# A change to a kernel

A Trainium2 kernel in Tile for eight cores. Each change is traced through the code before it is run; then its result is given, and at the end why.

## The inputs

From the reference program:

~~~python
D_MODEL = 1024
BATCH = 1
SEQ = 256
DEPTH = 2
D_FF = 2816
CONV_K = 4
SSM_EXPAND = 2
SSM_INNER = SSM_EXPAND * D_MODEL
SSM_HEAD_DIM = 64
SSM_HEADS = SSM_INNER // SSM_HEAD_DIM
SSM_GROUPS = 4
SSM_STATE = 128
SSM_CONV_DIM = SSM_INNER + 2 * SSM_GROUPS * SSM_STATE
SSM_CHUNK = 128
DN_HEADS = 8
DN_HEAD_K = 128
DN_HEAD_V = 128
DN_K_DIM = DN_HEADS * DN_HEAD_K
DN_V_DIM = DN_HEADS * DN_HEAD_V
DN_CONV_DIM = 2 * DN_K_DIM + DN_V_DIM
DN_CHUNK = 64
IN_SPLIT_SIZES = (SSM_INNER, SSM_CONV_DIM, SSM_HEADS,
                  DN_CONV_DIM, DN_V_DIM, DN_HEADS, DN_HEADS,
                  D_MODEL, D_MODEL)
IN_DIM = sum(IN_SPLIT_SIZES)
EPS = 1e-6
kernel_name = "hybrid_ssd_gdn_macaron_trunk"
_drawn_inputs = setup_float32
def setup_float32(seed: int = 0) -> dict:
    key = jax.random.key(0)
    k = jax.random.split(key, 23)
    f32 = jnp.float32
    def dense(kk, shape, fan_in):
        return jax.random.normal(kk, shape, f32) * fan_in ** -0.5
    def gain(kk, shape):
        return 1.0 + 0.02 * jax.random.normal(kk, shape, f32)
    def dt_bias(kk, shape):
        u = jax.random.uniform(kk, shape, f32)
        dt = jnp.exp(u * (math.log(0.1) - math.log(1e-3)) + math.log(1e-3))
        return dt + jnp.log(-jnp.expm1(-dt))
    def a_log(kk, shape):
        return jnp.log(jax.random.uniform(kk, shape, f32, 1.0, 16.0))
    L = DEPTH
    return {
        "x": jax.random.normal(k[0], (BATCH, SEQ, D_MODEL), f32),
        "ffn1_norm": gain(k[1], (L, D_MODEL)),
        "ffn1_w_in": dense(k[2], (L, D_MODEL, 2 * D_FF), D_MODEL),
        "ffn1_w_out": dense(k[3], (L, D_FF, D_MODEL), D_FF),
        "mix_norm": gain(k[4], (L, D_MODEL)),
        "w_in": dense(k[5], (L, D_MODEL, IN_DIM), D_MODEL),
        "ssm_conv_w": dense(k[6], (L, CONV_K, SSM_CONV_DIM), CONV_K),
        "ssm_conv_b": 0.02 * jax.random.normal(k[7], (L, SSM_CONV_DIM), f32),
        "ssm_dt_bias": dt_bias(k[8], (L, SSM_HEADS)),
        "ssm_a_log": a_log(k[9], (L, SSM_HEADS)),
        "ssm_d": 1.0 + 0.1 * jax.random.normal(k[10], (L, SSM_HEADS), f32),
        "ssm_norm": gain(k[11], (L, SSM_INNER)),
        "ssm_w_branch": dense(k[12], (L, SSM_INNER, D_MODEL), SSM_INNER),
        "dn_conv_w": dense(k[13], (L, CONV_K, DN_CONV_DIM), CONV_K),
        "dn_dt_bias": dt_bias(k[14], (L, DN_HEADS)),
        "dn_a_log": a_log(k[15], (L, DN_HEADS)),
        "dn_norm": gain(k[16], (L, DN_HEAD_V)),
        "dn_w_branch": dense(k[17], (L, DN_V_DIM, D_MODEL), DN_V_DIM),
        "w_out": dense(k[18], (L, D_MODEL, D_MODEL), D_MODEL),
        "ffn2_norm": gain(k[19], (L, D_MODEL)),
        "ffn2_w_in": dense(k[20], (L, D_MODEL, 2 * D_FF), D_MODEL),
        "ffn2_w_out": dense(k[21], (L, D_FF, D_MODEL), D_FF),
        "final_norm": gain(k[22], (D_MODEL,)),
    }
def setup_float32(seed=0):
    import zlib
    import numpy as np
    out = dict(_drawn_inputs(seed))
    spreads = {}
    factors = {'ffn1_norm': 3.879,
     'ssm_conv_b': 2.948,
     'ssm_norm': 17.561,
     'dn_norm': 29.208,
     'ffn2_norm': 5.748,
     'final_norm': 7.957}
    for name, (base, spread) in spreads.items():
        noise = np.random.default_rng([zlib.crc32(name.encode()), seed]).standard_normal(out[name].shape)
        drawn = base * np.exp(spread * noise) if base else spread * noise
        out[name] = __import__('jax').numpy.asarray(drawn.astype(out[name].dtype))
    for name, factor in factors.items():
        out[name] = (out[name] * factor).astype(out[name].dtype)
    return out
def setup_inputs():
    return {k: jnp.asarray(v).astype(jnp.bfloat16) for k, v in setup_float32(0).items()}
~~~

## The kernel

This version passes the check below. Parts that the changes do not touch are left out, as marked.

~~~python
import numpy as np
import ml_dtypes
from concourse import mybir
import concourse.bass as bass
AF = mybir.ActivationFunctionType
ALU = mybir.AluOpType
AX = mybir.AxisListType
BF = mybir.dt.bfloat16
F32 = mybir.dt.float32
C8 = ("core_a", "core_b", "hbm")
GROUPS = [list(range(8))]
L = 2
EPS = 1e-6
def input_shard_spec():
    return {
        "ffn1_w_out": (None, C8, None),
        "ffn2_w_out": (None, C8, None),
        "ssm_dt_bias": (None, C8),
        "ssm_a_log": (None, C8),
        "ssm_d": (None, C8),
        "dn_dt_bias": (None, C8),
        "dn_a_log": (None, C8),
# ... lines 23 to 48 left out
ENG = mybir.EngineType
TICK = 8192 / 2.4
class Ham:
    def __init__(self):
        self.tick, self.cols, self.streak = 0, 0, 0
    def add(self, t, cols):
        k = int((t + 8700) / TICK)
        while self.tick < k:
            self.streak = self.streak + 1 if self.cols >= 3060 else 0
            self.cols = 0
            self.tick += 1
        self.cols += cols
        cyc = (1 / 1.2, 1 / 2.4, 1 / 1.95)[min(self.streak, 2)]
        return max(25, cols * cyc)
HOP = {"PE": 180, "DVE": 90, "ACT": 90, "POOL": 100, "SP": 0}
class Op:
    __slots__ = ("eng", "cost", "lat", "dma", "fn", "deps", "order", "tail", "bias", "nd", "succ", "ready", "start", "end", "key", "load", "gate", "inst", "send", "slack", "cols", "warm", "bank")
class Rec:
    def __init__(self, tc):
        self.tc, self.nc = tc, tc.nc
        self.ops, self.w, self.r, self.touch, self.tags = [], {}, {}, {}, {}
        self.bias = 0
        self.last_sp = None
        self.streams = {}
    def alloc(self, tag, bufs, tile):
        self.tags.setdefault((tag, bufs), []).append(tile.name)
        return tile
    @staticmethod
    def span(ap):
        n = ap.tensor.name
        if n.startswith("bank"):
            return n, 0, 1 << 30
        pairs = list(ap.ap)
        ps = pairs[0][0]
        lo = ap.offset % ps if ps else 0
        return n, lo, lo + 1 + sum((c - 1) * st for st, c in pairs[1:])
    def add(self, eng, cost, reads, writes, fn, lat=0, dma=None, after=()):
        op = Op()
        op.eng, op.cost, op.fn, op.lat, op.dma, op.bias = eng, cost, fn, lat, dma, self.bias
        op.deps, op.order = set(after), set()
        op.load, op.gate, op.inst, op.send, op.cols, op.warm = False, None, None, False, 0, 0
        i = len(self.ops)
        for ap in reads:
            n, lo, hi = self.span(ap)
            op.deps.update(j for a, b, j in self.w.get(n, ()) if a < hi and lo < b)
        for ap in writes:
            n, lo, hi = self.span(ap)
            op.deps.update(j for a, b, j in self.w.get(n, ()) if a < hi and lo < b)
            op.deps.update(j for a, b, j in self.r.get(n, ()) if a < hi and lo < b)
        for ap in reads:
            n, lo, hi = self.span(ap)
            self.r.setdefault(n, []).append((lo, hi, i))
            self.touch.setdefault(n, []).append(i)
        for ap in writes:
            n, lo, hi = self.span(ap)
            if not n.startswith("bank"):
                self.w[n] = [t for t in self.w.get(n, ()) if not (lo <= t[0] and t[1] <= hi)]
                self.r[n] = [t for t in self.r.get(n, ()) if not (lo <= t[0] and t[1] <= hi)]
            self.w.setdefault(n, []).append((lo, hi, i))
            self.touch.setdefault(n, []).append(i)
        op.deps.discard(i)
        if eng == "SP":
            if self.last_sp is not None:
                op.order.add(self.last_sp)
            self.last_sp = i
        self.ops.append(op)
        return i
    def place(self):
        ops = self.ops
        for (tag, bufs), names in self.tags.items():
            names = [n for n in names if n in self.touch]
            for k, n in enumerate(names):
# ... lines 121 to 226 left out
    def issue(self, placed):
        ops = self.ops
        with self.tc.manual_schedule(engines={ENG.PE, ENG.DVE, ENG.Activation, ENG.Pool, ENG.SP}):
            for i in placed:
# ... lines 231 to 236 left out
                if ops[i].gate is not None:
                    self.tc.add_manual_dep(ops[i].inst, ops[ops[i].gate].inst.name, mybir.DependencyInfo(
                        mybir.DependencyClass.Sync, mybir.DependencyReason.DATA), reason="behind the send")
class RecEng:
    WR = ("out", "accum_out")
    def __init__(self, rec, eng, real):
        self.rec, self.eng, self.real = rec, eng, real
# ... lines 244 to 254 left out
            psum = any(v.tensor.name.startswith("bank") for v in aps.values())
# ... lines 256 to 273 left out
    def __init__(self, rec):
        nc = rec.nc
        self.vector = RecEng(rec, "DVE", nc.vector)
        self.scalar = RecEng(rec, "ACT", nc.scalar)
        self.gpsimd = RecEng(rec, "POOL", nc.gpsimd)
        self.inline_tensor = nc.inline_tensor
        self.real = nc
class Bank:
    def __init__(self, K, tile, tag, f32):
        self.K, self.tile, self.first = K, tile, True
        self.tag, self.f32, self.used = tag, f32, 0
    def __getitem__(self, key):
        return self.tile[key]
    def mm(self, out, lhsT, rhs, stop=False):
        K = self.K
        start, self.first = self.first, False
        n = out.free_size()
        cost = max(25, 0.56 * n) * (4 if rhs.dtype == F32 else 1)
        i = K.rec.add("PE", cost, [lhsT, rhs], [out], lambda: K.rnc.tensor.matmul(
            out, lhsT=lhsT, rhs=rhs, start=start, stop=stop, skip_group_check=True))
        K.rec.ops[i].cols = n * (4 if rhs.dtype == F32 else 1)
        K.rec.ops[i].bank = self
        self.used = max(self.used, out.offset % 512 + n)
    def tr(self, out, in_, ident):
        self.first = False
        i = self.K.rec.add("PE", 70, [in_, ident], [out], lambda: self.K.rnc.tensor.transpose(out, in_, ident))
        self.K.rec.ops[i].cols = 128
        self.K.rec.ops[i].bank = self
class Kern:
    STOP = None
    DOUBLE = {"PQ", "YX", "Wn", "macc", "rstd1", "sqd", "h0", "h1", "ss0", "ss1"}
    def __init__(self, tc, ins, outs, wp, cp, ap, ap1, pp, pd):
        self.rec = Rec(tc)
        self.rnc, rnc = tc.nc, RecNC(self.rec)
        self.hf = 0
        self.pd = pd
        self.tc, self.nc, self.ins, self.out = tc, rnc, ins, outs[0]
        self.wp, self.cp, self.ap, self.ap1, self.pp = wp, cp, ap, ap1, pp
    def bank(self, shape=(128, 512), dt=F32, kind="P"):
        pool = self.pp if kind == "P" else self.pd
        tag = f"{kind}{self.hf}"
        return Bank(self, self.rec.alloc(tag, 2, pool.tile(list(shape), dt, name="bank", tag=tag)), tag, dt == F32)
    def warm(self):
        for b in self.rec.live.values():
            if b.f32 and b.used <= 384:
                self.rnc.tensor.matmul(b.tile[:, 384:512], lhsT=self.onesb[:], rhs=self.onesb[:], start=False, stop=False, skip_group_check=True)
                return
    def t(self, shape, dt, name):
        pool = self.ap if name in self.DOUBLE else self.ap1
        tag = f"{name}_{self.hf}"
        return self.rec.alloc(tag, 2 if pool is self.ap else 1, pool.tile(list(shape), dt, name=name, tag=tag))
    @property
    def hf(self):
        return self._hf
    @hf.setter
    def hf(self, v):
        self._hf = v
        self.rec.bias = 2500 * (1 - v)
    def dma(self, out, in_, dur=None, eng="SP"):
        if dur is None:
            nb = in_.free_size() * in_.shape[0] * (4 if in_.dtype == F32 else 2)
            run = 1
            for st, c in reversed(list(in_.ap)):
                if st != run:
                    break
                run *= c
            run *= 4 if in_.dtype == F32 else 2
            dur = max(10, nb / 335.0 * max(1.0, 512.0 / run) if run >= 64 else nb / run * 0.45)
        sb = [v for v in (in_,) if self.is_sb(v)], [v for v in (out,) if self.is_sb(v)]
        q = self.rnc.sync if eng == "SP" else self.rnc.gpsimd
        return self.rec.add(eng, 380 if eng == "SP" else 500, sb[0], sb[1], lambda: q.dma_start(out=out, in_=in_), lat=900, dma=dur)
    def is_sb(self, ap):
        return ap.tensor.name not in self.ext
    def load_x(self):
        nc, ins, cp = self.nc, self.ins, self.cp
        self.x = cp.tile([128, 2, 1024], BF, name="x")
        self.nrm0 = cp.tile([8, 128], BF, name="nrm0")
        self.ncol0 = cp.tile([128, 8], F32, name="ncol0")
        self.xo = cp.tile([128, 2, 128], BF, name="xo")
        self.cb = cp.tile([128, 8, 128], BF, name="cb")
# ... lines 354 to 359 left out
        def later(i):
            if i == 2:
                self.dma(out=self.x[:, 1, :], in_=ins["x"][0, 128:256, :])
            if i == 6:
                self.dma(out=self.xo[:], in_=ins["x"][0].rearrange("(a p) f -> p a f", p=128)[:, :, bass.ds(pid * 128, 128)])
                self.dma(out=self.cb[:, 1:8, :].rearrange("p a b -> p (a b)"), in_=tcb[:, 128:1024])
        self.load_ffn(0, "ffn1", later)
        self.epsc = cp.tile([128, 1], F32, name="epsc")
        nc.vector.memset(self.epsc[:], EPS)
        self.onesb = cp.tile([128, 128], BF, name="onesb")
        nc.vector.memset(self.onesb[:], 1.0)
        self.one_f = cp.tile([128, 1], F32, name="one_f")
        nc.vector.memset(self.one_f[:], 1.0)
        self.ident = self.cb[:, 0, :]
# ... lines 374 to 380 left out
    def alloc_weights(self):
# ... lines 382 to 384 left out
        for n in ("ffn1", "ffn2"):
            f[n + "g"] = wp.tile([128, 8, 384], BF, name=f"{n}g")
            f[n + "u"] = wp.tile([128, 8, 384], BF, name=f"{n}u")
            f[n + "o"] = wp.tile([128, 3, 1024], BF, name=f"{n}o")
# ... lines 389 to 393 left out
        w["bs"] = wp.tile([128, 16, 128], BF, name="wbs")
        w["bd"] = wp.tile([128, 8, 128], BF, name="wbd")
        w["o"] = wp.tile([128, 8, 128], BF, name="wo")
        self.rec.bias = 0
        for l in range(L):
            w = dict(f)
            w["c"] = [wp.tile([128, 8, 256], BF, name=f"wx{l}")] + [
                wp.tile([128, 8, 128], BF, name=f"w{s}{l}") for s in ("B", "C", "q", "k", "v", "zd", "gd")]
            w["zg"] = wp.tile([128, 8, 384], BF, name=f"wzg{l}")
            w["sm"] = wp.tile([128, 8, 6], BF, name=f"wsm{l}")
            self.W.append(w)
    def wdma(self, out, in_):
        op = self.rec.ops[self.dma(out=out, in_=in_)]
        op.load, op.slack = True, self.slack
        if self.behind is not None:
            op.order.add(self.behind)
    def load_ffn(self, l, f, hook=lambda i: None):
        nc, ins, w, pid = self.nc, self.ins, self.W[l], self.pid
# ... lines 412 to 423 left out
    def load_mix(self, l):
        nc, ins, w, pid = self.nc, self.ins, self.W[l], self.pid
        src = ins["w_in"][l].rearrange("(k p) f -> p k f", p=128)
        grp = self.grp
        def ld(dst, off, n):
            step = 8 if l or n < 128 else 4
            for k in range(0, 8, step):
                self.wdma(dst[:, k:k + step, :], src[:, k:k + step, bass.ds(off, n)])
# ... lines 432 to 436 left out
    def load_mix1(self, l):
        src, w, pid, grp = self.ins["w_in"][l].rearrange("(k p) f -> p k f", p=128), self.W[l], self.pid, self.grp
        def ld(dst, off, n):
            step = 8 if l or n < 128 else 4
            for k in range(0, 8, step):
                self.wdma(dst[:, k:k + step, :], src[:, k:k + step, bass.ds(off, n)])
# ... lines 443 to 449 left out
    def load_mix2(self, l):
        nc, ins, w = self.nc, self.ins, self.W[l]
        self.wdma(w["bs"][:].rearrange("p (c t) f -> p c t f", t=2), ins["ssm_w_branch"][l].rearrange("(c p t) f -> p c t f", p=128, t=2))
        self.wdma(w["bd"][:], ins["dn_w_branch"][l].rearrange("(k p) f -> p k f", p=128))
        self.wdma(w["o"][:], ins["w_out"][l].rearrange("(k p) f -> p k f", p=128))
    def load_params(self):
        nc, ins, cp, pid, grp = self.nc, self.ins, self.cp, self.pid_a, self.grp_a
        self.rows = rows = cp.tile([56, 128], BF, name="prows")
        self.norm = norm = cp.tile([16, 128], BF, name="pnorm")
        nc.vector.memset(norm[:], 0.0)
        self.nrow = nrow = cp.tile([2, 256], BF, name="nrow")
        self.brow = cp.tile([128, L, 512], BF, name="brow")
        nc.vector.memset(self.brow[:], 0.0)
        self.srow = srow = cp.tile([1, L, 16], BF, name="srow")
        nc.vector.memset(srow[:], 0.0)
        def q(out, in_):
            self.dma(out=out, in_=in_, eng="POOL", dur=12)
        q(norm[0:2, :], ins["mix_norm"][:, :])
        q(norm[2:4, :], ins["ffn2_norm"][:, :])
        q(norm[4:6, :], ins["ffn1_norm"][:, bass.ds(pid * 128, 128)])
        q(norm[6:8, :], ins["dn_norm"][:, :])
        q(norm[12:13, :], ins["final_norm"][:].unsqueeze(0))
        cw = ins["ssm_conv_w"].rearrange("l k c -> (l k) c")
        dw = ins["dn_conv_w"].rearrange("l k c -> (l k) c")
        q(rows[0:16, :], cw[:, bass.ds(pid * 256, 256)].rearrange("r (t c) -> t r c", t=2))
        q(rows[16:32, :], cw[:, 2048:3072].rearrange("r (t c) -> t r c", t=2)[:, :, bass.ds(grp * 128, 128)])
        q(rows[32:56, :], dw.rearrange("r (t c) -> t r c", t=3)[:, :, bass.ds(pid * 128, 128)])
        q(nrow[:, :], ins["ssm_norm"][:, :])
        q(srow[:, :, 0:4], ins["ssm_dt_bias"][:, :].unsqueeze(0))
        q(srow[:, :, 4:5], ins["dn_dt_bias"][:, :].unsqueeze(0))
        q(srow[:, :, 6:10], ins["ssm_a_log"][:, :].unsqueeze(0))
        q(srow[:, :, 10:11], ins["dn_a_log"][:, :].unsqueeze(0))
        q(srow[:, :, 11:15], ins["ssm_d"][:, :].unsqueeze(0))
        cbias = ins["ssm_conv_b"][:, :].unsqueeze(0)
        q(self.brow[0:1, :, 0:256], cbias[:, :, bass.ds(pid * 256, 256)])
        q(self.brow[0:1, :, 256:384], cbias[:, :, bass.ds(grp * 128 + 2048, 128)])
        q(self.brow[0:1, :, 384:512], cbias[:, :, bass.ds(grp * 128 + 2560, 128)])
    def prep_norms(self):
        nc, cp = self.nc, self.cp
        self.onesc = cp.tile([128, 1], BF, name="onesc")
        nc.vector.memset(self.onesc[:], 1.0)
        self.hf = 1
        b = self.bank((128, 1024), BF, kind="D")
        b.tr(b[:, 0:16], self.norm[:], self.ident[0:16, 0:16])
        self.pcol = cp.tile([128, 16], F32, name="pcol")
        nc.vector.tensor_copy(out=self.pcol[:], in_=b[:, 0:16])
    def prep_params(self):
        nc, cp, rows, nrow, srow = self.nc, self.cp, self.rows, self.nrow, self.srow
        self.hf = 1
        self.onesr = cp.tile([1, 128], BF, name="onesr")
        nc.vector.memset(self.onesr[:], 1.0)
        b = self.bank((128, 1024), BF, kind="D")
        b.tr(b[:, 0:56], rows[:], self.ident[0:56, 0:56])
        for t in range(2):
            b.tr(b[:, 56 + 2 * t:58 + 2 * t], nrow[:, t::2], self.ident[0:2, 0:2])
        self.pcb = cp.tile([128, 56], BF, name="pcb")
        nc.vector.tensor_copy(out=self.pcb[:], in_=b[:, 0:56])
        self.nsc = cp.tile([128, 4], F32, name="nsc")
        nc.vector.tensor_copy(out=self.nsc[:], in_=b[:, 56:60])
        b = self.bank(kind="D")
        b.mm(b[:, 0:32], self.onesr[:], srow[:].rearrange("p a b -> p (a b)"), stop=True)
        self.sb = cp.tile([128, L, 16], F32, name="sbc")
        nc.vector.tensor_copy(out=self.sb[:].rearrange("p a b -> p (a b)"), in_=b[:, 0:32])
        self.nega = cp.tile([128, L, 5], F32, name="nega")
        nc.scalar.activation(out=self.nega[:], in_=self.sb[:, :, 6:11], func=AF.Exp)
        nc.vector.tensor_scalar(out=self.nega[:], in0=self.nega[:], scalar1=-1.0, scalar2=None, op0=ALU.mult)
        self.diag, self.dI = {}, {}
    def make_diag(self, l):
        nc, cp = self.nc, self.cp
        if True:
            if l == 0:
                self.diag_t = cp.tile([128, 7, 4, 128], BF, name="diag"), cp.tile([128, 4, 128], BF, name="dI")
            d, e = self.diag_t
            for t in (4, 5, 6, 0, 1, 2, 3):
                eng = nc.vector if t > 3 and not l else nc.gpsimd
                c = 8 * t + 4 * l
                eng.tensor_mul(out=d[:, t, :, :], in0=self.ident.unsqueeze(1).broadcast_to([128, 4, 128]),
                                     in1=self.pcb[:, c:c + 4].unsqueeze(2).broadcast_to([128, 4, 128]))
            nc.gpsimd.tensor_mul(out=e[:], in0=self.ident.unsqueeze(1).broadcast_to([128, 4, 128]),
                                 in1=self.sb[:, l, 11:15].unsqueeze(2).broadcast_to([128, 4, 128]))
            self.diag[l] = d
            self.dI[l] = e
    def xbuf(self, shape, name, hf):
        key = f"{name}{hf}"
        if key not in self.bufs:
            self.bufs[key] = self.cp.tile(list(shape), BF, name=f"x_{key}")
        return self.bufs[key]
    def exchange(self, hf, dst, src, st, **kw):
        slot = self.slots
        self.slots += 1
        def go():
            cc = self.cc
            inc = cc.remote_dma_broadcast_einops(dst, src, remote_sem=cc.sems[slot], **kw)
            return cc.wait_inc(cc.sems[slot], inc, acquire=[dst])
        nb = dst.free_size() * 128 * 2
        i = self.rec.add("POOL", 130, [src], [dst], go, lat=300, dma=nb / 360.0)
        self.rec.ops[i].send = True
        self.sent = i
    def gather(self, hf, dst, src, st="s"):
        self.exchange(hf, dst, src, st, repeat="R p f -> S p R f")
    def alltoall(self, hf, dst, src):
        self.exchange(hf, dst, src, "s", rearrange="R p S f -> S p R f")
    def rstd(self, ss, n, cnt=1):
        nc = self.nc
        lg = self.t([128, cnt], F32, f"lg{cnt}")
        nc.scalar.activation(out=lg[:], in_=ss, func=AF.Ln, scale=1.0 / n, bias=self.epsc[:])
        r = self.t([128, cnt], F32, f"rstd{cnt}")
        nc.scalar.activation(out=r[:], in_=lg[:], func=AF.Exp, scale=-0.5)
        return r
    def inv1p(self, e):
        n = e.shape[-1] if len(e.shape) == 2 else e.shape[1] * e.shape[2]
        f = self.t([128, 512], F32, "lnf")
        v = f[:, 0:n] if len(e.shape) == 2 else f[:, 0:n].rearrange("p (a b) -> p a b", a=e.shape[1])
        self.nc.scalar.activation(out=v, in_=e, func=AF.Ln, bias=self.one_f[:])
        self.nc.scalar.activation(out=e, in_=v, func=AF.Exp, scale=-1.0)
    def hilo(self, x, n, name):
        nc = self.nc
        p = self.t([128, 2, n], BF, name)
        nc.vector.tensor_copy(out=p[:, 0, :], in_=x[:])
        nc.vector.tensor_sub(out=p[:, 1, :], in0=x[:], in1=p[:, 0, :])
        return p
    def rowbc(self, r, hf):
        self.hf = hf
        b = self.bank(kind="D")
        p = self.hilo(r, 1, "rhl")
        for i in range(2):
            b.mm(b[:, 0:128], p[:, i, 0:1].broadcast_to([128, 128]), self.ident, stop=(i == 1))
        R = self.t([128, 128], F32, f"R{hf}")
        self.nc.scalar.activation(out=R[:], in_=b[:, 0:128], func=AF.Copy)
        return R
    def stage0(self, hf):
        self.hf = hf
        nc = self.nc
        sq = self.t([128, 1024], BF, "lnf")
        ss = self.t([128, 1], F32, f"ss0{hf}")
# ... lines 585 to 590 left out
        hT = self.xbuf([128, 8, 130], "hT", hf)
        for q in range(2):
            b = self.bank((128, 1024), BF)
            for k in range(4):
                b.tr(b[:, k * 128:(k + 1) * 128], self.x[:, hf, (4 * q + k) * 128:(4 * q + k + 1) * 128], self.ident)
            nc.vector.tensor_mul(out=hT[:, 4 * q:4 * q + 4, 0:128], in0=b[:, 0:512].rearrange("p (k t) -> p k t", k=4),
                                 in1=self.ncol0[:, 4 * q:4 * q + 4].unsqueeze(2).broadcast_to([128, 4, 128]))
        R = self.rowbc(r, hf)
        b = self.bank((128, 1024), BF, kind="D")
        b.tr(b[:, 0:128], self.xo[:, hf, :], self.ident)
        h = self.t([128, 128], F32, f"h{hf}")
        nc.vector.tensor_copy(out=h[:], in_=b[:, 0:128])
        return dict(hT=hT, r=r, R=R, h=h)
    def hsend(self, hf, h, col, final=False):
        self.hf = hf
        nc = self.nc
        pay = self.t([128, 130], BF, f"pay{hf}")
        w = self.pcol[:, col:col + 1]
        if final:
            hw = self.t([128, 128], BF, "hwf")
            nc.vector.tensor_scalar(out=hw[:], in0=h[:], scalar1=w, scalar2=None, op0=ALU.mult)
            b = self.bank((128, 1024), BF)
            b.tr(b[:, 0:128], hw[:], self.ident)
            nc.vector.tensor_copy(out=pay[:, 0:128], in_=b[:, 0:128])
        else:
            nc.vector.tensor_scalar(out=pay[:, 0:128], in0=h[:], scalar1=w, scalar2=None, op0=ALU.mult)
        sq = self.t([128, 128], BF, f"hsq{hf}")
        nc.scalar.activation(out=sq[:], in_=h[:], func=AF.Square)
        b = self.bank()
        b.mm(b[:, 0:1], sq[:], self.onesc[:], stop=True)
        nc.vector.tensor_copy(out=pay[:, 128:129], in_=b[:, 0:1])
        nc.vector.tensor_sub(out=pay[:, 129:130], in0=b[:, 0:1], in1=pay[:, 128:129])
        hT = self.xbuf([128, 8, 130], "hT", hf)
        self.gather(hf, hT[:], pay[:])
        ss = self.t([128, 1], F32, f"ss{hf}")
        nc.vector.tensor_reduce(out=ss[:], in_=hT[:, :, 128:130], axis=AX.XY, op=ALU.add)
        r = self.rstd(ss[:], 1024)
        d = dict(hT=hT, r=r, h=h)
        if not final:
            d["R"] = self.rowbc(r, hf)
        return d
    def ffn(self, l, f, hf, st):
        self.hf = hf
        nc, w = self.nc, self.W[l]
        hT, R, Rb = st["hT"], st["R"], st["R"]
        g, u = self.bank(), self.bank()
        for b, wt in ((g, w[f + "g"]), (u, w[f + "u"])):
            for m in range(3):
                for k in range(8):
                    b.mm(b[:, m * 128:(m + 1) * 128], wt[:, k, m * 128:(m + 1) * 128], hT[:, k, 0:128], stop=(m == 2 and k == 7))
        v3 = lambda b: b[:, 0:384].rearrange("p (m t) -> p m t", m=3)
        G = self.t([128, 3, 128], BF, "fG")
        nc.vector.tensor_mul(out=G[:], in0=v3(g), in1=R[:].unsqueeze(1).broadcast_to([128, 3, 128]))
        Gc = self.t([128, 3, 128], BF, "fC")
        nc.vector.tensor_scalar(out=Gc[:], in0=G[:], scalar1=-80.0, scalar2=None, op0=ALU.max)
        E = self.t([128, 3, 128], BF, "fE")
        nc.scalar.activation(out=E[:], in_=Gc[:], func=AF.Exp, scale=-1.0)
        GR = self.t([128, 3, 128], BF, "fS")
        nc.vector.tensor_mul(out=GR[:], in0=G[:], in1=Rb[:].unsqueeze(1).broadcast_to([128, 3, 128]))
        P = self.t([128, 3, 128], BF, "fP")
        nc.vector.tensor_mul(out=P[:], in0=v3(u), in1=GR[:])
        H = self.t([128, 3, 128], BF, "fH")
        self.inv1p(E[:])
        nc.vector.tensor_mul(out=H[:], in0=P[:], in1=E[:])
        pay = self.t([128, 8, 128], BF, f"rsp{hf}")
        q0 = 0
        for q, nm in enumerate((4, 4)):
            o = self.bank(kind="D")
            for m in range(nm):
                for k in range(3):
                    o.mm(o[:, m * 128:(m + 1) * 128], w[f + "o"][:, k, (q0 + m) * 128:(q0 + m + 1) * 128], H[:, k, :], stop=(m == nm - 1 and k == 2))
            dst = pay[:, q0:q0 + nm, :].rearrange("p m t -> p (m t)")
            q0 += nm
            if q % 2 == 0:
                nc.scalar.activation(out=dst, in_=o[:, 0:nm * 128], func=AF.Copy)
            else:
                nc.vector.tensor_copy(out=dst, in_=o[:, 0:nm * 128])
        rec = self.xbuf([128, 8, 128], "rsr", hf)
        self.alltoall(hf, rec[:], pay[:])
        s = self.bank()
        for r_ in range(8):
# ... lines 672 to 674 left out
        return h
    def proj(self, l, hf, st, tiles, kind):
        b = self.bank(kind=kind)
        for i, (wt, o) in enumerate(tiles):
            for k in range(8):
                b.mm(b[:, i * 128:(i + 1) * 128], wt[:, k, o:o + 128], st["hT"][:, k, 0:128], stop=(i == len(tiles) - 1 and k == 7))
        return b
    def evac_raw(self, b, n, raw, R, hf, carry, name):
        nc = self.nc
        nc.vector.tensor_mul(out=raw[:, :, 3:131], in0=b[:, 0:n * 128].rearrange("p (m t) -> p m t", m=n),
                             in1=R[:].unsqueeze(1).broadcast_to([128, n, 128]))
        if hf == 0:
            nc.gpsimd.memset(raw[:, :, 0:3], 0.0)
            carry[name] = raw
        else:
            nc.gpsimd.tensor_copy(out=raw[:, :, 0:3], in_=carry[name][:, :, 128:131])
    def silu(self, b, n, name):
        nc = self.nc
        T = self.t([128, n], BF, "cT%d" % n)
        nc.scalar.activation(out=T[:], in_=b[:, 0:n], func=AF.Exp, scale=-1.0)
        self.inv1p(T[:])
        S = self.t([128, n], BF, name)
        nc.vector.tensor_mul(out=S[:], in0=b[:, 0:n], in1=T[:])
        return S
    def mix_a(self, l, hf, st, carry):
        self.hf = hf
# ... lines 701 to 712 left out
        self.hf = hf
# ... lines 714 to 749 left out
        c.update(beta=beta, sp=sp, la=la, nac=nac, dec=dec, dte=dte, eac=eac)
    def mix_x(self, l, hf, st, c, carry):
        self.hf = hf
# ... lines 753 to 777 left out
    def mix_z(self, l, hf, st, c):
        self.hf = hf
# ... lines 780 to 785 left out
        TZ = self.t([128, 384], BF, "TZ")
# ... lines 787 to 790 left out
        c.update(TZ=TZ, sz=sz)
    def mix_zd(self, l, hf, st, c):
        self.hf = hf
# ... lines 794 to 799 left out
        Td = self.t([128, 256], BF, "Td")
        nc.scalar.activation(out=Td[:], in_=zd[:], func=AF.Exp, scale=-1.0)
        self.inv1p(Td[:])
        szd = self.t([128, 128], BF, "szd")
        nc.vector.tensor_mul(out=szd[:], in0=zd[:, 0:128], in1=Td[:, 0:128])
        c.update(szd=szd, gd=Td)
    def mix_y(self, l, hf, st, c, carry):
        self.hf = hf
        nc = self.nc
        yg, ssy = self.ssd(l, hf, c["xB"], c["BC"], c["sp"], c["dte"], c["eac"], c["dec"], c["sz"], st["r"], carry)
        py = self.t([128, 258], BF, "ypay")
        bT = self.bank((128, 1024), BF)
        for t in range(2):
            bT.tr(bT[:, t * 128:(t + 1) * 128], yg[:, t::2], self.ident)
        for t in range(2):
            i = 2 * t + l
            nc.vector.tensor_scalar(out=py[:, t * 128:(t + 1) * 128], in0=bT[:, t * 128:(t + 1) * 128],
                                    scalar1=self.nsc[:, i:i + 1], scalar2=None, op0=ALU.mult)
        nc.vector.tensor_copy(out=py[:, 256:257], in_=ssy[:])
        nc.vector.tensor_sub(out=py[:, 257:258], in0=ssy[:], in1=py[:, 256:257])
        yv = self.xbuf([128, 8, 258], "yv", hf)
        self.gather(hf, yv[:], py[:], "t")
        c["yv"] = yv
    def mix_o(self, l, hf, st, c, bo):
        self.hf = hf
        nc = self.nc
        sq = self.t([128, 128], BF, "osq")
        nc.scalar.activation(out=sq[:], in_=bo[:, 0:128], func=AF.Square)
        bs = self.bank(kind="D")
        bs.mm(bs[:, 0:128], self.onesb, sq[:], stop=True)
        ro = self.rstd(bs[:, 0:128], 128.0, 128)
        gz = self.t([128, 128], F32, "gz")
        nc.vector.tensor_mul(out=gz[:], in0=ro[:], in1=c["szd"][:])
        pd = self.t([128, 128], BF, "dpay")
        nc.vector.scalar_tensor_tensor(out=pd[:], in0=bo[:, 0:128], scalar=self.pcol[:, 6 + l:7 + l], in1=gz[:], op0=ALU.mult, op1=ALU.mult)
        dv = self.xbuf([128, 8, 128], "dv", hf)
        self.gather(hf, dv[:], pd[:])
        c["dv"] = dv
# ... lines 838 to 840 left out
        for hf in range(2):
# ... lines 842 to 844 left out
        for hf in range(2):
# ... lines 846 to 851 left out
    def ssd(self, l, hf, xB, BC, dtx, dte, eac, dec, sz, r, carry):
        nc = self.nc
        bcb = self.bank()
        bcb.mm(bcb[:, 0:128], BC[:, 0:128], BC[:, 128:256], stop=True)
        cbs = self.t([128, 128], BF, "cbs")
        nc.scalar.activation(out=cbs[:], in_=bcb[:, 0:128], func=AF.Copy)
        Mt = self.t([128, 4, 128], BF, "Mt")
        nc.vector.tensor_mul(out=Mt[:], in0=dec[:, 0:4, :], in1=cbs[:].unsqueeze(1).broadcast_to([128, 4, 128]))
        xdt = self.t([128, 4, 64], BF, "xdt")
        x4 = xB[:, 0:256].rearrange("p (h d) -> p h d", h=4)
        bc4 = lambda a: a.unsqueeze(2).broadcast_to([128, 4, 64])
        nc.vector.tensor_mul(out=xdt[:], in0=x4, in1=bc4(dtx[:, 0:4]))
        by = self.bank()
        for h in range(4):
            o = by[:, h * 64:(h + 1) * 64]
            by.mm(o, Mt[:, h, :], xdt[:, h, :])
            by.mm(o, self.dI[l][:, h, :], xB[:, h * 64:(h + 1) * 64], stop=(hf == 0 and h == 3))
        if hf == 0:
            xde = self.t([128, 4, 64], BF, "xde")
            nc.vector.tensor_mul(out=xde[:], in0=xdt[:], in1=bc4(dte[:, 0:4]))
            bs = self.bank()
            bs.mm(bs[:, 0:256], xB[:, 256:384], xde[:].rearrange("p h d -> p (h d)"), stop=True)
            S0 = self.t([128, 256], BF, "S0")
            nc.scalar.activation(out=S0[:], in_=bs[:, 0:256], func=AF.Copy)
            carry["S0"] = S0
        else:
            bo = self.bank()
            bo.mm(bo[:, 0:256], BC[:, 128:256], carry["S0"][:], stop=True)
            yo = self.t([128, 4, 64], BF, "yo")
            nc.vector.tensor_mul(out=yo[:], in0=bo[:, 0:256].rearrange("p (h d) -> p h d", h=4), in1=bc4(eac[:, 0:4]))
            by.mm(by[:, 0:256], self.ident, yo[:].rearrange("p h d -> p (h d)"), stop=True)
        yg = self.t([128, 256], BF, f"yg{hf}")
        nc.vector.scalar_tensor_tensor(out=yg[:], in0=by[:, 0:256], scalar=r[:, 0:1], in1=sz[:, 0:256], op0=ALU.mult, op1=ALU.mult)
        sq = self.t([128, 256], BF, "ysq")
        ssy = self.t([128, 1], F32, f"ssy{hf}")
        nc.scalar.activation(out=sq[:], in_=yg[:], func=AF.Square, accum_out=ssy[:])
        return yg, ssy
    def deltanet(self, l, hf, c, carry):
        self.hf = hf
        nc, qkv, beta, dte, eac, dec = self.nc, c["qkv"], c["beta"], c["dte"], c["eac"], c["dec"]
        sqd = self.t([128, 128], BF, "sqd")
        ss = self.t([128, 2], F32, "ssqk")
# ... lines 894 to 914 left out
        PQ = self.t([128, 2, 128], BF, "PQ")
# ... lines 916 to 919 left out
        YX = self.t([128, 2, 128], BF, "YX")
        nc.vector.tensor_sub(out=YX[:], in0=self.ident2, in1=PQ[:])
        fl = lambda a: a.rearrange("p a b -> p (a b)")
        def square(PQ, full):
            b = self.bank(kind="D")
            b.mm(b[:, 0:128], PQ[:, 1, :], PQ[:, 0, :], stop=not full)
            if full:
                b.mm(b[:, 128:256], PQ[:, 0, :], PQ[:, 1, :], stop=True)
            n = 256 if full else 128
            PQ = self.t([128, 2, 128], BF, "PQ")
            nc.vector.tensor_copy(out=fl(PQ[:])[:, 0:n], in_=b[:, 0:n])
            return PQ
        def apply(PQ, YX, full=True):
            n = 256 if full else 128
            b = self.bank(kind="D")
            b.mm(b[:, 0:n], self.ident, fl(YX[:])[:, 0:n])
            b.mm(b[:, 0:128], YX[:, 1, :], PQ[:, 0, :], stop=not full)
            if full:
                b.mm(b[:, 128:256], PQ[:, 0, :], YX[:, 1, :], stop=True)
            YX = self.t([128, 2, 128], BF, "YX")
            nc.scalar.activation(out=fl(YX[:])[:, 0:n], in_=b[:, 0:n], func=AF.Copy)
            return YX
        for lev in range(3):
            PQ = square(PQ, lev < 2)
            YX = apply(PQ, YX)
# ... lines 945 to 947 left out
        PQ = self.t([128, 2, 128], BF, "PQ")
        nc.scalar.activation(out=fl(PQ[:]), in_=b[:, 0:256], func=AF.Copy, scale=-1.0)
        for lev in range(3):
            if lev:
                PQ = square(PQ, lev < 2)
            YX = apply(PQ, YX, lev < 2)
# ... lines 954 to 968 left out
        if hf == 0:
# ... lines 970 to 975 left out
            carry["Sd"] = Sd
        bo = self.bank(kind="D")
        bo.mm(bo[:, 0:128], vn[:], A2[:, 1, :], stop=(hf == 0))
        if hf == 1:
            bo.mm(bo[:, 0:128], qe[:], self.ident, stop=True)
        return bo
    def merge(self, l, hf, mx, st):
        self.hf = hf
        nc, w, yv = self.nc, self.W[l], mx["yv"]
        ssg = self.t([128, 4], F32, "ssg")
        nc.vector.tensor_reduce(out=ssg[:], in_=yv[:, :, 256:258].rearrange("p (g c) o -> p g c o", c=2), axis=AX.XY, op=ALU.add)
        rg = self.rstd(ssg[:], 512.0, 4)
        bs = self.bank()
        for c in range(8):
            for t in range(2):
                kt = 2 * c + t
                bs.mm(bs[:, (c // 2) * 128:(c // 2 + 1) * 128], yv[:, c, t * 128:(t + 1) * 128], w["bs"][:, kt, :], stop=(kt == 15))
        acc = None
        for g in range(4):
# ... lines 995 to 1012 left out
        pay = self.t([128, 128], BF, f"mpay{hf}")
# ... lines 1014 to 1022 left out
    def finish(self, hf, st):
        self.hf = hf
        nc = self.nc
        o = self.t([128, 8, 128], BF, "lnf")
        nc.vector.tensor_scalar(out=o[:], in0=st["hT"][:, :, 0:128], scalar1=st["r"][:, 0:1], scalar2=None, op0=ALU.mult)
        self.dma(out=self.out[0, hf * 128:(hf + 1) * 128, :], in_=o[:].rearrange("p a b -> p (a b)"))
# ... lines 1029 to 1034 left out
        self.bufs, self.slots = {}, 0
# ... lines 1036 to 1041 left out
        st = [self.stage0(hf) for hf in range(2)]
# ... lines 1043 to 1080 left out
        for hf in range(2):
# ... lines 1082 to 1088 left out
def kernel(tc, ins, outs):
    with (
        tc.sbuf_pool(name="wpool", bufs=1) as wp,
        tc.sbuf_pool(name="cpool", bufs=1) as cp,
        tc.sbuf_pool(name="apool", bufs=2) as ap,
        tc.sbuf_pool(name="apool1", bufs=1) as ap1,
        tc.psum_pool(name="ppool", bufs=2) as pp,
        tc.psum_pool(name="dpool", bufs=2) as pd,
    ):
        Kern(tc, ins, outs, wp, cp, ap, ap1, pp, pd).run()
~~~

## The check

Each version is built for the chip and then run in the instruction-level simulator with its race detector on. The run must end, and the outputs must be finite and agree with the reference within bounds. A version can fail by a data race, a semaphore race, a deadlock, NaN or inf, wrong values, a read of memory that it has not written, or a refusal by the build. The simulator fills memory that was never written with NaN and refuses most reads of bytes that still belong to an earlier tile. Tile gives a tile its slot at its first write; tiles of one tag take their slots in the order in which the code first writes them, while other ready work may be reordered; a deadlock over slots is found when the kernel is built.

## Change 1, to the kernel above

~~~diff
--- before.py
+++ after.py
@@ -75,36 +75,34 @@
         return tile
     @staticmethod
     def span(ap):
-        n = ap.tensor.name
-        if n.startswith("bank"):
-            return n, 0, 1 << 30
-        pairs = list(ap.ap)
+        if ap.tensor.name.startswith("bank"):
+            return ap.tensor.name, 0, 1 << 30, 0, 128
+        pairs, size = list(ap.ap), 4 if ap.dtype == F32 else 2
         ps = pairs[0][0]
         lo = ap.offset % ps if ps else 0
-        return n, lo, lo + 1 + sum((c - 1) * st for st, c in pairs[1:])
+        p = ap.offset // ps if ps else 0
+        return ap.tensor.name, lo * size, (lo + 1 + sum((c - 1) * st for st, c in pairs[1:])) * size, p, p + pairs[0][1]
     def add(self, eng, cost, reads, writes, fn, lat=0, dma=None, after=()):
         op = Op()
         op.eng, op.cost, op.fn, op.lat, op.dma, op.bias = eng, cost, fn, lat, dma, self.bias
         op.deps, op.order = set(after), set()
         op.load, op.gate, op.inst, op.send, op.cols, op.warm = False, None, None, False, 0, 0
         i = len(self.ops)
-        for ap in reads:
-            n, lo, hi = self.span(ap)
-            op.deps.update(j for a, b, j in self.w.get(n, ()) if a < hi and lo < b)
-        for ap in writes:
-            n, lo, hi = self.span(ap)
-            op.deps.update(j for a, b, j in self.w.get(n, ()) if a < hi and lo < b)
-            op.deps.update(j for a, b, j in self.r.get(n, ()) if a < hi and lo < b)
-        for ap in reads:
-            n, lo, hi = self.span(ap)
-            self.r.setdefault(n, []).append((lo, hi, i))
+        def hit(lst, lo, hi, p, q):
+            return (t[4] for t in lst if t[0] < hi and lo < t[1] and t[2] < q and p < t[3])
+        rd, wr = [self.span(ap) for ap in reads], [self.span(ap) for ap in writes]
+        for n, *box in rd + wr:
+            op.deps.update(hit(self.w.get(n, ()), *box))
+        for n, *box in wr:
+            op.deps.update(hit(self.r.get(n, ()), *box))
+        for n, *box in rd:
+            self.r.setdefault(n, []).append((*box, i))
             self.touch.setdefault(n, []).append(i)
-        for ap in writes:
-            n, lo, hi = self.span(ap)
+        for n, lo, hi, p, q in wr:
             if not n.startswith("bank"):
-                self.w[n] = [t for t in self.w.get(n, ()) if not (lo <= t[0] and t[1] <= hi)]
-                self.r[n] = [t for t in self.r.get(n, ()) if not (lo <= t[0] and t[1] <= hi)]
-            self.w.setdefault(n, []).append((lo, hi, i))
+                for d in (self.w, self.r):
+                    d[n] = [t for t in d.get(n, ()) if not (lo <= t[0] and t[1] <= hi and p <= t[2] and t[3] <= q)]
+            self.w.setdefault(n, []).append((lo, hi, p, q, i))
             self.touch.setdefault(n, []).append(i)
         op.deps.discard(i)
         if eng == "SP":
@@ -454,13 +452,12 @@
         self.wdma(w["o"][:], ins["w_out"][l].rearrange("(k p) f -> p k f", p=128))
     def load_params(self):
         nc, ins, cp, pid, grp = self.nc, self.ins, self.cp, self.pid_a, self.grp_a
-        self.rows = rows = cp.tile([56, 128], BF, name="prows")
-        self.norm = norm = cp.tile([16, 128], BF, name="pnorm")
-        nc.vector.memset(norm[:], 0.0)
-        self.nrow = nrow = cp.tile([2, 256], BF, name="nrow")
+        self.rows = rows = cp.tile([128, 128], BF, name="prows")
+        nc.vector.memset(rows[:], 0.0)
+        norm = rows[56:72, :]
         self.brow = cp.tile([128, L, 512], BF, name="brow")
         nc.vector.memset(self.brow[:], 0.0)
-        self.srow = srow = cp.tile([1, L, 16], BF, name="srow")
+        self.srow = srow = cp.tile([128, L, 16], BF, name="srow")
         nc.vector.memset(srow[:], 0.0)
         def q(out, in_):
             self.dma(out=out, in_=in_, eng="POOL", dur=12)
@@ -474,12 +471,12 @@
         q(rows[0:16, :], cw[:, bass.ds(pid * 256, 256)].rearrange("r (t c) -> t r c", t=2))
         q(rows[16:32, :], cw[:, 2048:3072].rearrange("r (t c) -> t r c", t=2)[:, :, bass.ds(grp * 128, 128)])
         q(rows[32:56, :], dw.rearrange("r (t c) -> t r c", t=3)[:, :, bass.ds(pid * 128, 128)])
-        q(nrow[:, :], ins["ssm_norm"][:, :])
-        q(srow[:, :, 0:4], ins["ssm_dt_bias"][:, :].unsqueeze(0))
-        q(srow[:, :, 4:5], ins["dn_dt_bias"][:, :].unsqueeze(0))
-        q(srow[:, :, 6:10], ins["ssm_a_log"][:, :].unsqueeze(0))
-        q(srow[:, :, 10:11], ins["dn_a_log"][:, :].unsqueeze(0))
-        q(srow[:, :, 11:15], ins["ssm_d"][:, :].unsqueeze(0))
+        q(rows[72:76, :], ins["ssm_norm"].rearrange("l (c t) -> t l c", t=2))
+        q(srow[0:1, :, 0:4], ins["ssm_dt_bias"][:, :].unsqueeze(0))
+        q(srow[0:1, :, 4:5], ins["dn_dt_bias"][:, :].unsqueeze(0))
+        q(srow[0:1, :, 6:10], ins["ssm_a_log"][:, :].unsqueeze(0))
+        q(srow[0:1, :, 10:11], ins["dn_a_log"][:, :].unsqueeze(0))
+        q(srow[0:1, :, 11:15], ins["ssm_d"][:, :].unsqueeze(0))
         cbias = ins["ssm_conv_b"][:, :].unsqueeze(0)
         q(self.brow[0:1, :, 0:256], cbias[:, :, bass.ds(pid * 256, 256)])
         q(self.brow[0:1, :, 256:384], cbias[:, :, bass.ds(grp * 128 + 2048, 128)])
@@ -490,24 +487,17 @@
         nc.vector.memset(self.onesc[:], 1.0)
         self.hf = 1
         b = self.bank((128, 1024), BF, kind="D")
-        b.tr(b[:, 0:16], self.norm[:], self.ident[0:16, 0:16])
-        self.pcol = cp.tile([128, 16], F32, name="pcol")
-        nc.vector.tensor_copy(out=self.pcol[:], in_=b[:, 0:16])
-    def prep_params(self):
-        nc, cp, rows, nrow, srow = self.nc, self.cp, self.rows, self.nrow, self.srow
-        self.hf = 1
-        self.onesr = cp.tile([1, 128], BF, name="onesr")
-        nc.vector.memset(self.onesr[:], 1.0)
-        b = self.bank((128, 1024), BF, kind="D")
-        b.tr(b[:, 0:56], rows[:], self.ident[0:56, 0:56])
-        for t in range(2):
-            b.tr(b[:, 56 + 2 * t:58 + 2 * t], nrow[:, t::2], self.ident[0:2, 0:2])
+        b.tr(b[:, 0:128], self.rows[:], self.ident)
+        self.pcol = cp.tile([128, 20], F32, name="pcol")
+        nc.vector.tensor_copy(out=self.pcol[:], in_=b[:, 56:76])
+        self.nsc = self.pcol[:, 16:20]
         self.pcb = cp.tile([128, 56], BF, name="pcb")
         nc.vector.tensor_copy(out=self.pcb[:], in_=b[:, 0:56])
-        self.nsc = cp.tile([128, 4], F32, name="nsc")
-        nc.vector.tensor_copy(out=self.nsc[:], in_=b[:, 56:60])
+    def prep_params(self):
+        nc, cp, srow = self.nc, self.cp, self.srow
+        self.hf = 1
         b = self.bank(kind="D")
-        b.mm(b[:, 0:32], self.onesr[:], srow[:].rearrange("p a b -> p (a b)"), stop=True)
+        b.mm(b[:, 0:32], self.onesb[:], srow[:].rearrange("p a b -> p (a b)"), stop=True)
         self.sb = cp.tile([128, L, 16], F32, name="sbc")
         nc.vector.tensor_copy(out=self.sb[:].rearrange("p a b -> p (a b)"), in_=b[:, 0:32])
         self.nega = cp.tile([128, L, 5], F32, name="nega")
@@ -618,12 +608,11 @@
         nc.scalar.activation(out=sq[:], in_=h[:], func=AF.Square)
         b = self.bank()
         b.mm(b[:, 0:1], sq[:], self.onesc[:], stop=True)
-        nc.vector.tensor_copy(out=pay[:, 128:129], in_=b[:, 0:1])
-        nc.vector.tensor_sub(out=pay[:, 129:130], in0=b[:, 0:1], in1=pay[:, 128:129])
+        nc.vector.tensor_copy(out=pay[:, 128:130].bitcast(F32), in_=b[:, 0:1])
         hT = self.xbuf([128, 8, 130], "hT", hf)
         self.gather(hf, hT[:], pay[:])
         ss = self.t([128, 1], F32, f"ss{hf}")
-        nc.vector.tensor_reduce(out=ss[:], in_=hT[:, :, 128:130], axis=AX.XY, op=ALU.add)
+        nc.vector.tensor_reduce(out=ss[:], in_=hT[:, :, 128:130].bitcast(F32), axis=AX.XY, op=ALU.add)
         r = self.rstd(ss[:], 1024)
         d = dict(hT=hT, r=r, h=h)
         if not final:
@@ -648,23 +637,24 @@
         GR = self.t([128, 3, 128], BF, "fS")
         nc.vector.tensor_mul(out=GR[:], in0=G[:], in1=Rb[:].unsqueeze(1).broadcast_to([128, 3, 128]))
         P = self.t([128, 3, 128], BF, "fP")
-        nc.vector.tensor_mul(out=P[:], in0=v3(u), in1=GR[:])
         H = self.t([128, 3, 128], BF, "fH")
         self.inv1p(E[:])
-        nc.vector.tensor_mul(out=H[:], in0=P[:], in1=E[:])
+        nc.vector.tensor_mul(out=P[:], in0=v3(u), in1=GR[:])
+        for ms in (slice(0, 2), slice(2, 3)):
+            nc.vector.tensor_mul(out=H[:, ms, :], in0=P[:, ms, :], in1=E[:, ms, :])
         pay = self.t([128, 8, 128], BF, f"rsp{hf}")
-        q0 = 0
-        for q, nm in enumerate((4, 4)):
-            o = self.bank(kind="D")
-            for m in range(nm):
-                for k in range(3):
-                    o.mm(o[:, m * 128:(m + 1) * 128], w[f + "o"][:, k, (q0 + m) * 128:(q0 + m + 1) * 128], H[:, k, :], stop=(m == nm - 1 and k == 2))
-            dst = pay[:, q0:q0 + nm, :].rearrange("p m t -> p (m t)")
-            q0 += nm
-            if q % 2 == 0:
-                nc.scalar.activation(out=dst, in_=o[:, 0:nm * 128], func=AF.Copy)
+        os = [self.bank(kind="D") for q in range(2)]
+        for ks in ((0, 1), (2,)):
+            for q, o in enumerate(os):
+                for m in range(4):
+                    for k in ks:
+                        o.mm(o[:, m * 128:(m + 1) * 128], w[f + "o"][:, k, (4 * q + m) * 128:(4 * q + m + 1) * 128], H[:, k, :], stop=(m == 3 and k == 2))
+        for q, o in enumerate(os):
+            dst = pay[:, 4 * q:4 * q + 4, :].rearrange("p m t -> p (m t)")
+            if q:
+                nc.scalar.activation(out=dst, in_=o[:, :], func=AF.Copy)
             else:
-                nc.vector.tensor_copy(out=dst, in_=o[:, 0:nm * 128])
+                nc.vector.tensor_copy(out=dst, in_=o[:, :])
         rec = self.xbuf([128, 8, 128], "rsr", hf)
         self.alltoall(hf, rec[:], pay[:])
         s = self.bank()
@@ -815,8 +805,7 @@
             i = 2 * t + l
             nc.vector.tensor_scalar(out=py[:, t * 128:(t + 1) * 128], in0=bT[:, t * 128:(t + 1) * 128],
                                     scalar1=self.nsc[:, i:i + 1], scalar2=None, op0=ALU.mult)
-        nc.vector.tensor_copy(out=py[:, 256:257], in_=ssy[:])
-        nc.vector.tensor_sub(out=py[:, 257:258], in0=ssy[:], in1=py[:, 256:257])
+        nc.vector.tensor_copy(out=py[:, 256:258].bitcast(F32), in_=ssy[:])
         yv = self.xbuf([128, 8, 258], "yv", hf)
         self.gather(hf, yv[:], py[:], "t")
         c["yv"] = yv
@@ -983,7 +972,7 @@
         self.hf = hf
         nc, w, yv = self.nc, self.W[l], mx["yv"]
         ssg = self.t([128, 4], F32, "ssg")
-        nc.vector.tensor_reduce(out=ssg[:], in_=yv[:, :, 256:258].rearrange("p (g c) o -> p g c o", c=2), axis=AX.XY, op=ALU.add)
+        nc.vector.tensor_reduce(out=ssg[:], in_=yv[:, :, 256:258].bitcast(F32).rearrange("p (g c) o -> p g (c o)", c=2), axis=AX.X, op=ALU.add)
         rg = self.rstd(ssg[:], 512.0, 4)
         bs = self.bank()
         for c in range(8):
~~~

### Trace

1. Hunks in order.
   - `span`/`add`: recorder boxes become bytes plus a partition range.
   - `load_params`: `prows` grows to [128,128], `norm` becomes `rows[56:72, :]`, `nrow` becomes rows 72 to 75, and `srow` is 128 partitions tall.
   - `prep_norms`/`prep_params`: one 128x128 transpose; `pcol` is 20 wide; `nsc` is a view of it; `pcb` moves; `onesr` gives way to `onesb`.
   - `hsend`: the hi/lo pair becomes one fp32 written through a bitcast.
   - `ffn`: the `P` write moves, `H` is written in two pieces, two D banks are open together, and the evacuation engines swap.
   - `mix_y`/`merge`: the same fp32 bitcast for `ssy`, with a new rearrange.

2. Recorder boxes: can a real overlap be missed? For `rows[72:76, :]` the pitch is 128 elements and the offset 9216, so lo = 0, hi = 128*2 = 256 bytes, p = 72, q = 76. The memset box is (0, 256, 0, 128), so `hit` is true and the DMA follows the memset. The transpose reads (0, 256, 0, 128) and meets every row DMA. Pruning now also requires `p <= t[2] and t[3] <= q`, so a DMA to rows 0 to 15 prunes neither the memset nor another DMA. The old pruning by column alone relied on write-after-write chaining; the new one keeps each box. Tuples are (lo, hi, p, q, i), and `t[4]` is i. Bank boxes are (0, 1<<30, 0, 128), so any two accesses of one bank of which at least one is a write remain ordered.

3. Mixed dtypes. `pay[:, 128:130].bitcast(F32)` has pitch 65 and offset 64, giving lo = 256 and hi = 260 bytes. The gather reads `pay[:]` as 0 to 260 bytes, so the send depends on this write. For `hT` the fp32 view has pitch 520, step 65 and offset 64: bytes 256 to (64+1+7*65)*4 = 2080. The exchange writes 0 to 2080. The read is ordered behind it. A read of the tile's bf16 part uses the same byte unit, so the two views agree.

4. Do lost false dependences matter? Only accesses in different partitions or bytes lose an edge. The printed views have partitions in dim 0 at the row pitch, so `offset // ps` is the true start partition. `place`, `simulate` and `call` are partly left out; nothing is claimed about them.

5. Parameters: who writes each row? `norm[0:2]` to `norm[6:8]` land on rows 56 to 63, and `norm[12:13]` on row 68. The convolution rows 0 to 55 are unchanged, and 72 to 75 take the SSM norm. Rows 64 to 67, 69 to 71 and 76 to 127 hold the memset's zeros. No row reaches the PE unwritten.

6. SSM norm order. The old column 56+2t+l held `nrow[l, 2p+t]`. The new `"l (c t) -> t l c"` puts `[l, 2c+t]` on row 72+2t+l. After the transpose this is column 72+2t+l, and `pcol` copies `b[:, 56:76]`, so it becomes pcol column 16+2t+l. `mix_y` takes `nsc[:, 2*t+l]`. The same values arrive. The source has step 2, so the DMA has 2-byte runs: 4*128 = 512 elements. The Trainium skill's DMA page says such a last dim becomes one descriptor per element; 512 is small. The [2,2,128] against [4,128] shapes follow the form already used by `rows[0:16, :]`.

7. The transpose: input [128,128] bf16, output 128 bf16 columns in a bf16 bank, unit step and even count, so every pair is aligned. `pcol` reads from byte 112 of the bank as bf16 on VectorE, a multiple of 2. `pcb` reads 0 to 55. Identity is full `self.ident`, already used by `stage0`.

8. `srow`: all 128 partitions are memset, and DMAs fill partition 0. The product with `onesb` sums row 0 and 127 zero rows, so `sb` is unchanged. `onesb` is written in `load_x`. Is `pcb` available for `make_diag`? `prep_norms` now makes it; the call order in `run` is left out. Space: `norm` (256 bytes), `nrow`, `onesr` and `nsc` go; the taller tiles cost no more bytes per partition.

9. `hsend` bitcast. Byte 256 is a multiple of 4, the row of `pay` is 260 bytes, and `hT` blocks are at 260k+256, all multiples of 4. The copy is PSUM fp32 to SBUF fp32. The reduction over [128,8,1] with XY sums eight fp32 values per token; formerly it summed eight hi plus eight lo. Value question: the low half of an fp32, seen as bf16, can look like NaN or inf. Does anything compute on it as bf16? `ffn` and `proj` read `hT[:, k, 0:128]`, `finish` reads `0:128`, and the reduction reads fp32. The exchange only moves bytes. Whether the simulator inspects moved bf16 values is not something the code settles; a small doubt stays.

10. `ffn`: `P` after `inv1p`. `u` is read later, but no bank allocation falls between, so the P-tag slots are not needed meanwhile. `E` is complete before either H piece. `H[:, 0:2]` covers bytes 0 to 512 and `H[:, 2:3]` 512 to 768; matmuls with k = 0, 1 meet only the first, and k = 2 meets the second.

11. Two D banks: tag `D{hf}` has 2 slots. `os[0]`'s first matmul comes before `os[1]`'s first in code order. Does any op needed to finish them need a third D bank? The k = 2 matmuls need H and the weights `w[f + "o"]`; the two evacuations need `pay`. No third allocation lies between, so both slots drain. Total banks are 4 tags times 2 = 8.

12. Accumulation. On `os[0]` the first matmul m=0, k=0 starts and clears the bank's bits. m=0, k=1 adds; m=1, k=0 finds bits clear and overwrites; through m=3. Then k=2 for m = 0 to 3 finds bits set and adds, as the Trainium skill's PSUM page states. `os[1]` is another bank with its own `first`. Stop is on m=3, k=2, the last. `warm` skips a bank whose `used` exceeds 384; here `used` is 512 when recording ends.

13. Evacuation: `o[:, :]` is 512 columns, all written; `pay` pieces are 4*128. VectorE reads bank 0 and ScalarE bank 1, so no collision. Each reader depends on all the bank's recorded matmuls.

14. `mix_y`: `py[:, 256:258]` starts at byte 512, and the row is 516 bytes; `yv` blocks start at 516c+512, aligned. The branch matmuls read columns 0 to 255 only.

15. `merge`: the bitcast gives [128,8,1] with steps 129 and 1. Grouping `(g c)` to g=4, c=2, then `(c o)` with o of size 1 gives [128,4,2], inner step 129. Merging across a size-1 dim is a valid view; a strict builder could object, which the code does not decide. Reducing X leaves [128,4], the shape of `ssg`, summing cores 2g and 2g+1, as before.

16. Weighing. No certain fault follows from the printed lines. The riskiest new access is the fp32 view of gathered bf16 bytes in `hT` and `yv`, closed by the 4-byte alignment and by `pay[:, 128:130].bitcast(F32)` writing exactly those bytes. Remaining doubts are a finiteness check on moved bf16 halves and the size-1 merge. The forecast is that it passes.

Verdict before the run: it passes the check (chance of passing: 72 in 100).

### Result

The version produced NaN or inf.

~~~text
concourse.bass_interp.WorkerFailure: Worker process crashed during simulation: 2 (exit code 1), 8 (exit code 1)
Worker 2 raised bass_rust.NonfiniteError: pay0_221 has 1 nan elements, 0.006009615384615385%
(The other workers' errors are in this exception's `raised`, and on stderr.)
~~~

## Trying a fix

Worker 2 reports one NaN in `pay0_221`; 1/16640 is 0.006009615384615385%, and 16640 = 128*130 is the bf16 element count of `pay` in `hsend`, half 0. Worker 8's own message is not printed. The change writes an fp32 sum through `pay[:, 128:130].bitcast(F32)`. Its low 16 bits become bf16 column 128; all-ones exponent bits there with a nonzero fraction read as NaN, although the sum is finite. `self.gather(hf, hT[:], pay[:])` then sends the payload as bf16. Step 9 left this open. A repair must make both columns finite bf16 numbers while keeping the sum's precision: the hi/lo pair does, whereas an fp32 view of the send rests on how the finiteness check types the tile. `py[:, 256:258]` in `mix_y` has the same slip; its pair and the reduction in `merge` return too.

~~~diff
--- before.py
+++ after.py
@@ -609,9 +609,10 @@
         b = self.bank()
         b.mm(b[:, 0:1], sq[:], self.onesc[:], stop=True)
-        nc.vector.tensor_copy(out=pay[:, 128:130].bitcast(F32), in_=b[:, 0:1])
+        nc.vector.tensor_copy(out=pay[:, 128:129], in_=b[:, 0:1])
+        nc.vector.tensor_sub(out=pay[:, 129:130], in0=b[:, 0:1], in1=pay[:, 128:129])
         hT = self.xbuf([128, 8, 130], "hT", hf)
         self.gather(hf, hT[:], pay[:])
         ss = self.t([128, 1], F32, f"ss{hf}")
-        nc.vector.tensor_reduce(out=ss[:], in_=hT[:, :, 128:130].bitcast(F32), axis=AX.XY, op=ALU.add)
+        nc.vector.tensor_reduce(out=ss[:], in_=hT[:, :, 128:130], axis=AX.XY, op=ALU.add)
         r = self.rstd(ss[:], 1024)
         d = dict(hT=hT, r=r, h=h)
@@ -806,5 +807,6 @@
             nc.vector.tensor_scalar(out=py[:, t * 128:(t + 1) * 128], in0=bT[:, t * 128:(t + 1) * 128],
                                     scalar1=self.nsc[:, i:i + 1], scalar2=None, op0=ALU.mult)
-        nc.vector.tensor_copy(out=py[:, 256:258].bitcast(F32), in_=ssy[:])
+        nc.vector.tensor_copy(out=py[:, 256:257], in_=ssy[:])
+        nc.vector.tensor_sub(out=py[:, 257:258], in0=ssy[:], in1=py[:, 256:257])
         yv = self.xbuf([128, 8, 258], "yv", hf)
         self.gather(hf, yv[:], py[:], "t")
@@ -973,5 +975,5 @@
         nc, w, yv = self.nc, self.W[l], mx["yv"]
         ssg = self.t([128, 4], F32, "ssg")
-        nc.vector.tensor_reduce(out=ssg[:], in_=yv[:, :, 256:258].bitcast(F32).rearrange("p (g c) o -> p g (c o)", c=2), axis=AX.X, op=ALU.add)
+        nc.vector.tensor_reduce(out=ssg[:], in_=yv[:, :, 256:258].rearrange("p (g c) o -> p g c o", c=2), axis=AX.XY, op=ALU.add)
         rg = self.rstd(ssg[:], 512.0, 4)
         bs = self.bank()
~~~

Every payload column is again a bf16 value computed from finite numbers, so neither exchange carries half of an fp32 word. The sum formats and reductions are those of the passing kernel, and the byte-and-partition boxes order them as well. No tile or bank is added. The merged parameter transpose, the packed rows and the split feed-forward accumulation stay; a fault in one of them that the early stop hid is the remaining risk, and it looks small. Chance of passing: 88 in 100.

The patched version passed the check.

The run confirms that with the hi/lo pairs and their reductions back the version passes; it was not run on a chip. The patch cures the reported NaN and gives up the fp32 word in `hsend`, `mix_y` and `merge`. Nothing tested the `mix_y` hunk alone. "keeping the sum's precision" is too strong: two bf16 numbers hold fewer significand bits than fp32. "must make both columns finite bf16 numbers" is also more than the run shows: a payload typed fp32 throughout might pass as well.

## Why change 1 failed

The deciding rule is that a NaN found on the way fails the version, even where no arithmetic uses the value. It comes from the check and the message; likely the send's read of the whole BF tile met it, since the message names no instruction. Before the change these lines were protected because a rounded value and its difference stood there, both real bf16 numbers.

On a chip these halves would only be carried as bytes, since the printed bf16 readers stop at column 127 and the sum reads fp32, so only the checker objects.

The trace in hindsight. Step 9 reached the place. It stated that the low half "can look like NaN or inf", searched only for arithmetic on it, and set aside the sender with "The exchange only moves bytes". It kept the rest as a small doubt. Step 16 then named the fp32 views of `hT` and `yv` as the riskiest access and called that closed, when the access to fear was the bf16 read of the fp32 bytes by the send.

The check already listed NaN among the failures. A bf16 pattern is NaN or inf when eight exponent bits are all ones, about 1 in 256 for evenly spread bits. With 128 such values per `pay`, two halves and eight cores, a hit was likely on the first sends. Had the NaN rule been taken to cover moved values, that estimate would have turned the doubt into the forecast.

Step 14 checked the alignment of `py[:, 256:258]` and the columns that the matmuls read, and missed the same exposure in the send; no run shows that tile failing. Step 15's size-1 merge did not stop the build, since the failing version reached the simulation; the patched version no longer has it, so its values are not tested there.

To carry over. When a change packs fp32 bits into a bf16 tile through a bitcast, check the dtype of every later read of those bytes, sends included, because this simulator reported a half that reads as a bf16 NaN even though no arithmetic uses it as bf16.
